# A change to a kernel

A Trainium2 kernel in Tile. Each change is traced through the code before it is run; then its result is given, and at the end why.

## The inputs

From the reference program:

~~~python
D_MODEL = 2048
BATCH = 1
SEQ = 256
DEPTH = 1
GRID_W = 64
EPS = 1e-6
ROPE_THETA = 10000.0
DA_HEADS = 4
DA_HEAD_DIM = 128
DA_WIDTH = DA_HEADS * 2 * DA_HEAD_DIM
Q_BLOCK = 128
NA_HEADS = 8
NA_HEAD_DIM = 128
NA_WIDTH = NA_HEADS * NA_HEAD_DIM
NA_KH_MAX = 8
NA_KW = 16
D_FF = 4 * D_MODEL
N_BRANCHES = 2
IN_SPLITS = [DA_WIDTH, DA_WIDTH, DA_WIDTH, NA_WIDTH, NA_WIDTH, NA_WIDTH, N_BRANCHES * D_MODEL]
IN_COLS = sum(IN_SPLITS)
PE_DIM = 256
MIX_WIDTH = D_MODEL
ML_WIDTH = MIX_WIDTH // 2
ML_HEADS = 4
ML_DV = ML_WIDTH // ML_HEADS
ML_DQK = ML_DV // 2
ML_QK = ML_HEADS * ML_DQK
ML_CONV = 4
ML_CHUNK = 64
HG_WIDTH = MIX_WIDTH - ML_WIDTH
HG_EXPAND = 128
HG_HEADS = HG_WIDTH // HG_EXPAND
HG_DV = HG_WIDTH // HG_HEADS
HG_FDIM = HG_HEADS * HG_EXPAND
HG_CHUNK = 64
SPLIT_SIZES = (ML_QK, ML_QK, ML_WIDTH, ML_WIDTH, ML_WIDTH, ML_HEADS, ML_HEADS,
               HG_FDIM, HG_FDIM, HG_WIDTH, HG_WIDTH)
IN_COLS_2 = sum(SPLIT_SIZES)
_drawn_inputs = setup_inputs
def setup_inputs(seed=0):
    out = dict(first_inputs(seed))
    for name, value in second_inputs(seed + 1).items():
        if name != "x":
            out[name + "_2"] = value
    return out
def setup_inputs(seed=0):
    import zlib
    import numpy as np
    out = dict(_drawn_inputs(seed))
    spreads = {}
    factors = {'na_rpb': 3.279,
     'conv_b_2': 8.0,
     'ml_b_i_2': 64.0,
     'ml_norm_w_2': 8.0,
     'hg_lb_2': 3.043,
     'hg_norm_w_2': 5.051,
     'pe_norm_w_2': 40.51}
    for name, (base, spread) in spreads.items():
        noise = np.random.default_rng([zlib.crc32(name.encode()), seed]).standard_normal(out[name].shape)
        drawn = base * np.exp(spread * noise) if base else spread * noise
        out[name] = __import__('jax').numpy.asarray(drawn.astype(out[name].dtype))
    for name, factor in factors.items():
        out[name] = (out[name] * factor).astype(out[name].dtype)
    return out
~~~

## The kernel

This version passes the check below.

~~~python
import math
from contextlib import ExitStack
import numpy as np
import concourse.bass as bass
import concourse.tile as tile
from concourse import mybir
F32 = mybir.dt.float32
F32R = mybir.dt.float32r
I8 = mybir.dt.int8
I32 = mybir.dt.int32
AF = mybir.ActivationFunctionType
ALU = mybir.AluOpType
AX = mybir.AxisListType
P = 128
T = 256
D = 2048
EPS = 1e-6
SCALE = 128.0 ** -0.5
LAMBDA_INIT = 0.8 - 0.6 * math.exp(0.0)
NEG = -1e30
C_MIX, C_MLP, C_N2, C_PE = 0, 16, 32, 48
C_SUB, C_LAM, C_CW, C_CB, C_LB, C_BIF = 64, 66, 70, 102, 110, 126
C_ML = 134
NCOL = 150
K_ID, K_ONE = 0, 128
NCONST = 256
K_WIN, K_ROPE = 0, 64
NCONST_A = 64 + 2 * T
K_U, K_TRI = 0, 128
NCONST_C = 384
class Acts:
    def __init__(self):
        self.tiles = []
    def both(self, kt):
        return self.tiles[kt // 2][:, kt % 2, :, :].rearrange("p s t -> p (s t)")
    def hi(self, kt, t=None):
        x = self.tiles[kt // 2][:, kt % 2, 0, :]
        return x if t is None else x[:, t * P : (t + 1) * P]
    def lo(self, kt, t=None):
        x = self.tiles[kt // 2][:, kt % 2, 1, :]
        return x if t is None else x[:, t * P : (t + 1) * P]
def body(nc, tc, a, tap=lambda n, x: None):
    with ExitStack() as ctx:
        _body(ctx, nc, tc, a, tap)
def _body(ctx, nc, tc, a, tap):
    V, S, G, TE = nc.vector, nc.scalar, nc.gpsimd, nc.tensor
    def pool(name, bufs=1, psum=False, stack=ctx):
        kw = {"space": bass.MemoryType.PSUM} if psum else {}
        return stack.enter_context(tc.tile_pool(name=name, bufs=bufs, **kw))
    cpool = pool("const")
    rawp = pool("raw", 3)
    wp = pool("wsplit", 4)
    actp = pool("act", 16)
    mmp = pool("mm", 4, True)
    tpp = pool("tp", 2, True)
    atp = pool("at", 2, True)
    uid = [0]
    def nm(s):
        uid[0] += 1
        return f"{s}_{uid[0]}"
    def ps_mm():
        return mmp.tile([P, 512], F32, tag="mm", name=nm("mm"))
    def ps_tp():
        return tpp.tile([P, 512], F32, tag="tp", name=nm("tp"))
    def ps_at():
        return atp.tile([P, 512], F32, tag="at", name=nm("at"))
    def act2():
        return actp.tile([P, 2, 2, T], F32R, tag="act", name=nm("act"))
    last_copy = [None]
    def split_w(r):
        wh = wp.tile([P, 1024], F32R, tag="wh", name=nm("wh"))
        wl = wp.tile([P, 1024], F32R, tag="wl", name=nm("wl"))
        last_copy[0] = S.activation(wh, r, AF.Copy)
        V.tensor_tensor(wl, r, wh.bitcast(F32), ALU.subtract)
        return wh, wl
    def load_unit(src):
        raw = rawp.tile([P, 2048], F32, tag="raw", name=nm("raw"))
        nc.sync.dma_start(raw, src)
        parts = []
        for h in range(2):
            parts.append(split_w(raw[:, h * 1024 : (h + 1) * 1024]))
        return parts
    pending = []
    behind_units = []
    def flush():
        while pending:
            pending.pop(0)()
    def panel(src, acts, nunits, lead=1, after=None):
        ps = [ps_mm(), ps_mm()]
        nk = nunits * 4
        def step(t, kt, parts):
            k = kt % 4
            wh, wl = (w[:, (k % 2) * 512 : (k % 2 + 1) * 512] for w in parts[k // 2])
            h, l = acts.hi(kt, t), acts.lo(kt, t)
            TE.matmul(ps[t], h, wh, start=(kt == 0), stop=False)
            TE.matmul(ps[t], h, wl, start=False, stop=False)
            TE.matmul(ps[t], l, wh, start=False, stop=(kt == nk - 1))
        last = []
        for u in range(nunits):
            with tc.issue_after(after.ins) if u == 0 and after is not None else ExitStack():
                parts = load_unit(src[u])
            if u >= nunits - lead:
                last.append((u, parts))
                continue
            for kt in range(4 * u, 4 * u + 4):
                for t in range(2):
                    step(t, kt, parts)
            if u == 1:
                flush()
            for _ in range(2):
                if behind_units:
                    behind_units.pop(0)()
        for t in range(2):
            for u, parts in last:
                for kt in range(4 * u, 4 * u + 4):
                    step(t, kt, parts)
        return ps
    def chunk_mm(ps, parts, acts, nk, w0=0):
        def wide(kt):
            i = w0 + kt
            w = parts[i // 8][0][:, (i % 8) * P : (i % 8 + 1) * P]
            TE.matmul(ps, w, acts.both(kt), start=(kt == 0), stop=(kt == nk - 1))
        def narrow(kt):
            i = w0 + kt
            w = parts[i // 8][1][:, (i % 8) * P : (i % 8 + 1) * P]
            TE.matmul(ps[:, 0:T], w, acts.hi(kt), start=False, stop=False)
        half = nk // 2
        for kt in range(half):
            wide(kt)
        for kt in range(nk):
            narrow(kt)
        for kt in range(half, nk):
            wide(kt)
    def chunk(src, acts):
        parts = load_unit(src)
        ps = ps_mm()
        chunk_mm(ps, parts, acts, 16)
        flush()
        return ps
    def chunk_pair(src_a, src_b, acts, after):
        with tc.issue_after(after.ins):
            parts = [load_unit(src_a), load_unit(src_b)]
        ps = [ps_mm(), ps_mm()]
        def both(kt, part):
            for i in range(2):
                w = parts[i][kt // 8][part][:, (kt % 8) * P : (kt % 8 + 1) * P]
                if part == 0:
                    TE.matmul(ps[i], w, acts.both(kt), start=(kt == 0), stop=(kt == 15))
                else:
                    TE.matmul(ps[i][:, 0:T], w, acts.hi(kt), start=False, stop=False)
        for kt in range(15):
            both(kt, 0)
            if kt >= 4:
                both(kt - 4, 1)
        for kt in range(11, 16):
            both(kt, 1)
        both(15, 0)
        return ps
    def halves(out, ps, lo):
        with tc.high_priority():
            S.activation(lo, ps[:, T : 2 * T], AF.Copy)
            V.tensor_tensor(out, ps[:, 0:T], lo, ALU.add)
    cst = cpool.tile([P, NCONST], F32, name="cst")
    cols = cpool.tile([P, NCOL], F32, name="cols")
    eps = cpool.tile([P, 1], F32, name="eps")
    one1 = cpool.tile([P, 1], F32, name="one1")
    V.memset(eps, EPS)
    V.memset(one1, 1.0)
    ident = cst[:, K_ID : K_ID + P]
    ones = cst[:, K_ONE : K_ONE + P]
    def col(i):
        return cols[:, i : i + 1]
    small_n = [0]
    def small(w):
        return cpool.tile([P, w], F32, name=nm("s"))
    def rstd(ss, n, dim):
        sd = small(n)
        S.activation(sd, ss, AF.Sqrt, bias=eps, scale=1.0 / dim)
        r = small(n)
        V.reciprocal(r, sd)
        return r
    def load_sqrt(after):
        S.activation(small(1), after, AF.Sqrt)
    def split(acts, kt, src, colscale=None):
        n = src.shape[1]
        if kt // 2 == len(acts.tiles):
            acts.tiles.append(act2())
        tl = acts.tiles[kt // 2]
        if colscale is None:
            h, l = (tl[:, kt % 2 : kt % 2 + n, s, :] for s in range(2))
            last = S.activation(h, src, AF.Copy)
            V.tensor_tensor(l, src, h.bitcast(F32), ALU.subtract)
        else:
            for i in range(n):
                h, l = acts.hi(kt + i), acts.lo(kt + i)
                last = S.activation(h, src[:, i, :], AF.Copy, scale=colscale(kt + i))
                V.scalar_tensor_tensor(l, src[:, i, :], colscale(kt + i), h.bitcast(F32), ALU.mult, ALU.subtract)
        return last
    def split_T(acts, kt0, n, src, colscale=None, wide=False):
        for k in range(0, n, 2):
            tp = (ps_at if wide and k % 4 else ps_tp)().rearrange("p (k t) -> p k t", t=T)
            for i in range(2):
                for t in range(2):
                    TE.transpose(tp[:, i, t * P : (t + 1) * P], src(t)[:, (k + i) * P : (k + i + 1) * P], ident)
            last = split(acts, kt0 + k, tp, colscale)
        return last
    def row_of(r, dst, dg):
        ps = ps_tp()
        for t in range(2):
            V.tensor_scalar(dg[:, t * P : (t + 1) * P], ident, r[:, t : t + 1], None, ALU.mult)
        for t in range(2):
            TE.matmul(ps[:, t * P : (t + 1) * P], ones, dg[:, t * P : (t + 1) * P], start=True, stop=True)
        S.activation(dst, ps[:, 0:T], AF.Copy)
    def sumsq(src, accum, junk, scale=1.0):
        S.activation(junk, src, AF.Square, scale=scale, accum_out=accum)
    xn = Acts()
    stackA = ExitStack()
    gA = pool("gA", 12, stack=stackA)
    tA = pool("tA", 1, stack=stackA)
    def g4A(shape, dt=F32):
        return gA.tile(shape, dt, tag="g4", name=nm("g4"))
    def z2(shape=(P, 512), tag="z", bufs=3, p=None):
        return (p or tA).tile(list(shape), F32, tag=tag, name=nm(tag), bufs=bufs)
    def later(tile_, src, after):
        G.tensor_copy(tile_[0:1, 0:1], after)
        nc.gpsimd.dma_start(tile_, src)
    cols0 = tA.tile([P, 16], F32, name="cols0")
    nc.gpsimd.dma_start(cols0, a["cols"][:, C_MIX : C_MIX + 16])
    S.activation(small(1), one1, AF.Copy)
    xts, raws = [], []
    for g in range(8):
        if g % 2 == 0:
            xts.append(g4A([P, 4, T]))
            raws.append(rawp.tile([P, 2048], F32, tag="raw", name=nm("raw")))
        n = 2 if g == 0 else 1
        for j in range(n):
            k0, k1 = 2 * g + 2 * j // n, 2 * g + 2 * (j + 1) // n
            nc.sync.dma_start(xts[-1][:, k0 % 4 : k0 % 4 + k1 - k0, :], a["xT"][:, k0:k1, :])
            sl = slice(j * 1024 // n, (j + 1) * 1024 // n)
            nc.sync.dma_start(raws[-1][:, g % 2 * 1024 : (g % 2 + 1) * 1024][:, sl], a["w_0"][g][:, sl])
    warm = ps_at()
    zero = tA.tile([P, 512], F32, name="zero", tag="junk", bufs=1)
    V.memset(zero, 0.0)
    for i in range(2):
        TE.matmul(warm, zero[:, 0:P], zero, start=True, stop=True)
    first = [ps_mm() for _ in range(3)] + [ps_at()]
    for g in range(8):
        xn.tiles.append(act2())
        raw = raws[g // 2][:, g % 2 * 1024 : (g % 2 + 1) * 1024]
        wh = wp.tile([P, 1024], F32R, tag="wh", name=nm("wh"))
        wl = wp.tile([P, 1024], F32R, tag="wl", name=nm("wl"))
        n = 2 if g == 0 else 1
        for j in range(2):
            kt = 2 * g + j
            c, h, x = cols0[:, kt : kt + 1], xn.hi(kt), xts[g // 2][:, kt % 4, :]
            S.activation(h, x, AF.Copy, scale=c)
            V.scalar_tensor_tensor(xn.lo(kt), x, c, h.bitcast(F32), ALU.mult, ALU.subtract)
            if j < n:
                sl = slice(j * 1024 // n, (j + 1) * 1024 // n)
                S.activation(wh[:, sl], raw[:, sl], AF.Copy)
                V.tensor_tensor(wl[:, sl], raw[:, sl], wh[:, sl].bitcast(F32), ALU.subtract)
        def mm(j, c, part):
            kt = 2 * g + j
            sl = slice((4 * j + c) * P, (4 * j + c + 1) * P)
            if part == 0:
                TE.matmul(first[c], wh[:, sl], xn.both(kt), start=(kt == 0), stop=(kt == 15))
            else:
                TE.matmul(first[c][:, 0:T], wl[:, sl], xn.hi(kt), start=False, stop=False)
        if g < 7:
            for j in range(2):
                for part in range(2):
                    for c in range(4):
                        mm(j, c, part)
        else:
            for c in range(4):
                for j, part in ((0, 0), (0, 1), (1, 1), (1, 0)):
                    mm(j, c, part)
        if g == 1:
            there = xn.hi(2 * g)[0:1, 0:1].bitcast(F32)
            cstA = tA.tile([P, NCONST_A], F32, name="cstA")
            later(cstA, a["constsA"], there)
    rope_q = cstA[:, K_ROPE : K_ROPE + 2 * T].rearrange("p (s t) -> p s t", t=T)
    def rope_chunk(ps, dst, tabs):
        z, sw, lo = (z2([P, T], "z") for _ in range(3))
        halves(z, ps, lo)
        for i in range(2):
            S.activation(sw[64 * i : 64 * i + 64], z[64 - 64 * i : 128 - 64 * i], AF.Copy)
        G.tensor_tensor(sw, sw, tabs[:, 1, :], ALU.mult)
        V.tensor_tensor(z, z, tabs[:, 0, :], ALU.mult)
        V.tensor_tensor(dst, z, sw, ALU.add)
    w_q = a["w_q"]
    qaT = [g4A([P, 4, T]) for _ in range(2)]
    ss1 = small(8)
    for c in range(8):
        rope_chunk(first[c] if c < 4 else chunk(w_q[c - 4], xn), qaT[c // 4][:, c % 4, :], rope_q)
        if c == 0:
            later(cols, a["cols"], qaT[0][0:1, 0, 0:1])
            later(cst, a["consts"], qaT[0][0:1, 0, 0:1])
        if c >= 4:
            i = c - 4
            xp = g4A([P, 2, 512])
            G.tensor_copy(xp[0:1, 0, 0:1], qaT[0][0:1, i, 0:1])
            nc.sync.dma_start(xp, a["x"][:, :, i * 512 : (i + 1) * 512])
            with tc.issue_after(last_copy[0].ins):
                for t in range(2):
                    sumsq(xp[:, t, :], ss1[:, t * 4 + i : t * 4 + i + 1], z2([P, 512], "junk", 1))
    ss1r = small(2)
    V.tensor_reduce(ss1r, ss1.rearrange("p (t i) -> p t i", i=4), AX.X, ALU.add)
    r1 = rstd(ss1r, 2, D)
    r1s = small(2)
    V.tensor_scalar(r1s, r1, SCALE, None, ALU.mult)
    w_k = [chunk(w_q[4 + c], xn) for c in range(3)]
    r1row = tA.tile([P, T], F32, name="r1row")
    row_of(r1, r1row, z2([P, 512], "junk", 1))
    rope_k = tA.tile([P, 2, T], F32, name="rope_k")
    G.tensor_tensor(rope_k, rope_q, r1row.unsqueeze(1).to_broadcast([P, 2, T]), ALU.mult)
    lam_pr = small(2)
    V.tensor_tensor(lam_pr, cols[:, C_LAM : C_LAM + 2], cols[:, C_LAM + 2 : C_LAM + 4], ALU.mult)
    lam_ps = ps_at()
    TE.matmul(lam_ps[:, 0:2], ones, lam_pr, start=True, stop=True)
    lam_e = small(2)
    S.activation(lam_e, lam_ps[:, 0:2], AF.Exp)
    neglam = small(1)
    V.tensor_scalar(neglam, lam_e[:, 1:2], lam_e[:, 0:1], LAMBDA_INIT, ALU.subtract, ALU.subtract)
    def v_panels(src, acts, r, alloc, after=None):
        vt = [alloc([P, 1024]) for _ in range(2)]
        for p in range(2):
            ps = panel(src[p], acts, 4, 1, after if p == 0 else None)
            for t in range(2):
                S.activation(vt[t][:, p * 512 : (p + 1) * 512], ps[t], AF.Copy, scale=r[:, t : t + 1])
        return vt
    kaT = [g4A([P, 4, T]) for _ in range(2)]
    for c in range(8):
        rope_chunk(w_k[c] if c < 3 else chunk(w_q[4 + c], xn), kaT[c // 4][:, c % 4, :], rope_k)
    w_v = a["w_v"]
    va = v_panels(w_v[0:2], xn, r1, g4A)
    oa = Acts()
    ss_a = small(8)
    o_raw = [g4A([P, 2, 2, T]) for _ in range(2)]
    for h in range(4):
        pT_ps = ps_tp().rearrange("p (k t) -> p k t", t=T)
        for q in range(2):
            sc = ps_at().rearrange("p (c k) -> p c k", k=T)
            for c in range(2):
                i = (2 * h + c) % 4
                TE.matmul(sc[:, c, :], qaT[h // 2][:, i, q * P : (q + 1) * P], kaT[h // 2][:, i, :], start=True, stop=True)
            nmx = small(2)
            V.tensor_reduce(nmx, sc, AX.X, ALU.max, negate=True)
            V.tensor_scalar(nmx, nmx, r1s[:, q : q + 1], None, ALU.mult)
            e = z2([P, 2, T], "e", 2)
            sm = small(2)
            for c in range(2):
                S.activation(e[:, c, :], sc[:, c, :], AF.Exp, bias=nmx[:, c : c + 1], scale=r1s[:, q : q + 1], accum_out=sm[:, c : c + 1])
            rs = small(2)
            V.reciprocal(rs, sm)
            c1 = small(1)
            V.tensor_tensor(c1, rs[:, 1:2], neglam, ALU.mult)
            V.tensor_scalar(e[:, 0, :], e[:, 0, :], rs[:, 0:1], None, ALU.mult)
            pr = z2([P, T], "p", 2)
            V.scalar_tensor_tensor(pr, e[:, 1, :], c1, e[:, 0, :], ALU.mult, ALU.add)
            for k in range(2):
                TE.transpose(pT_ps[:, k, q * P : (q + 1) * P], pr[:, k * P : (k + 1) * P], ident)
        pT = z2([P, 2, T], "pT", 2)
        S.activation(pT, pT_ps, AF.Copy)
        o_ps = ps_at().rearrange("p (q v) -> p q v", v=T)
        for q in range(2):
            for k in range(2):
                TE.matmul(o_ps[:, q, :], pT[:, k, q * P : (q + 1) * P], va[k][:, h * T : (h + 1) * T], start=(k == 0), stop=(k == 1))
        S.activation(o_raw[h // 2][:, h % 2, :, :], o_ps, AF.Copy)
        for q in range(2):
            sumsq(o_raw[h // 2][:, h % 2, q, :], ss_a[:, 2 * h + q : 2 * h + q + 1], z2([P, T], "p", 2))
    rs_a = rstd(ss_a, 8, T)
    for h in range(4):
        on_t = []
        for q in range(2):
            z = z2([P, T], "p", 2)
            V.tensor_scalar(z, o_raw[h // 2][:, h % 2, q, :], rs_a[:, 2 * h + q : 2 * h + q + 1], 1.0 - LAMBDA_INIT, ALU.mult, ALU.mult)
            on_t.append(z)
        split_T(oa, 2 * h, 2, lambda t: on_t[t], lambda kt: col(C_SUB + kt % 2))
    qnT = [g4A([P, 4, T]) for _ in range(2)]
    knT = [g4A([P, 4, T]) for _ in range(2)]
    for c in range(8):
        halves(qnT[c // 4][:, c % 4, :], chunk(w_q[12 + c], xn), z2([P, T], "z"))
    for c in range(8):
        d = knT[c // 4][:, c % 4, :]
        halves(d, chunk(w_q[20 + c], xn), z2([P, T], "z"))
        G.tensor_tensor(d, d, r1row, ALU.mult)
    vn = v_panels(w_v[2:4], xn, r1, g4A)
    on = Acts()
    win = cstA[:, K_WIN : K_WIN + 64]
    for h in range(8):
        bias = tA.tile([P, 6, 64], F32, tag="bias", name=nm("bias"), bufs=4)
        G.tensor_copy(bias[0:1, 0, 0:1], qaT[1][0:1, 3, 0:1])
        nc.gpsimd.dma_start(bias, a["rpb"][:, 6 * h : 6 * h + 6, :])
        G.tensor_tensor(bias, bias, win.unsqueeze(1).to_broadcast([P, 6, 64]), ALU.add)
        sc = ps_at().rearrange("p (q k) -> p q k", k=T)
        for q in range(2):
            TE.matmul(sc[:, q, :], qnT[h // 4][:, h % 4, q * P : (q + 1) * P], knT[h // 4][:, h % 4, :], start=True, stop=True)
        s2 = z2([P, 2, T], "e", 2)
        for q in range(2):
            u0 = 2 - 2 * q
            V.scalar_tensor_tensor(
                s2[:, q, :], sc[:, q, :], r1s[:, q : q + 1], bias[:, u0 : u0 + 4, :].rearrange("p u c -> p (u c)"),
                ALU.mult, ALU.add,
            )
        nmx = small(2)
        V.tensor_reduce(nmx, s2, AX.X, ALU.max, negate=True)
        sm = small(2)
        for q in range(2):
            S.activation(s2[:, q, :], s2[:, q, :], AF.Exp, bias=nmx[:, q : q + 1], accum_out=sm[:, q : q + 1])
        rs = small(2)
        V.reciprocal(rs, sm)
        pT_ps = ps_tp().rearrange("p (k t) -> p k t", t=T)
        for q in range(2):
            V.tensor_scalar(s2[:, q, :], s2[:, q, :], rs[:, q : q + 1], None, ALU.mult)
            for k in range(2):
                TE.transpose(pT_ps[:, k, q * P : (q + 1) * P], s2[:, q, k * P : (k + 1) * P], ident)
        pT = z2([P, 2, T], "pT", 2)
        S.activation(pT, pT_ps, AF.Copy)
        o_ps = ps_at()[:, 0:T]
        for k in range(2):
            TE.matmul(o_ps, vn[k][:, h * P : (h + 1) * P], pT[:, k, :], start=(k == 0), stop=(k == 1))
        split(on, h, o_ps.unsqueeze(1))
    gates = [g4A([P, 4, T]) for _ in range(8)]
    for c in range(32):
        g = gates[c // 4][:, c % 4, :]
        halves(g, chunk(w_q[28 + c], xn), z2([P, T], "z"))
        G.tensor_tensor(g, g, r1row, ALU.mult)
        if c % 4 == 3:
            S.activation(gates[c // 4], gates[c // 4], AF.Sigmoid)
    mixed = Acts()
    for c in range(16):
        parts = load_unit(a["w_br"][c])
        ps = [ps_mm(), ps_mm()]
        for b, acts in enumerate((oa, on)):
            g = gates[4 * b + c // 4][:, c % 4, :]
            z, lo = z2([P, T], "zm", 4), z2([P, T], "z")
            chunk_mm(ps[b], parts, acts, 8, 8 * b)
            halves(z, ps[b], lo)
            G.tensor_tensor(g, g, z, ALU.mult)
        ga, gb = gates[c // 4][:, c % 4, :], gates[4 + c // 4][:, c % 4, :]
        V.tensor_tensor(ga, ga, gb, ALU.add)
        split(mixed, c, ga.unsqueeze(1))
    stackA.close()
    resp = pool("res")
    ee = [resp.tile([P, D], F32, name=f"ee{t}") for t in range(2)]
    res = [resp.tile([P, D], F32, name=f"res{t}") for t in range(2)]
    stackB = ExitStack()
    accp = pool("acc", 1, stack=stackB)
    tB = pool("tB", 1, stack=stackB)
    wrow = accp.tile([P, D], F32, name="wrow")
    yw = [accp.tile([P, D], F32, name=f"yw{t}") for t in range(2)]
    for t in range(2):
        nc.gpsimd.dma_start(res[t], a["x"][:, t, :])
    nc.gpsimd.dma_start(wrow, a["rows"][0:1, 0:D].to_broadcast([P, D]))
    pT = accp.tile([P, 2, T], F32, name="pT")
    nc.gpsimd.dma_start(pT, a["pT"])
    pa = Acts()
    pa.tiles.append(accp.tile([P, 2, 2, T], F32R, name="pa"))
    split(pa, 0, pT)
    def embed(u, parts):
        for c in range(2):
            ps = [ps_mm(), ps_mm()]
            for k in range(2):
                wh, wl = (w[:, c * 512 : (c + 1) * 512] for w in parts[k])
                for t in range(2):
                    h, l = pa.hi(k, t), pa.lo(k, t)
                    TE.matmul(ps[t], h, wh, start=(k == 0), stop=False)
                    TE.matmul(ps[t], h, wl, start=False, stop=False)
                    TE.matmul(ps[t], l, wh, start=False, stop=(k == 1))
            for t in range(2):
                o = (2 * u + c) * 512
                S.activation(ee[t][:, o : o + 512], ps[t], AF.Copy)
    def sum_rstd(ss, t, more=None):
        s2 = small(1)
        V.tensor_reduce(s2, ss[:, 4 * t : 4 * t + 4], AX.X, ALU.add)
        r = rstd(s2, 1, D)
        if more is not None:
            V.tensor_tensor(r, r, more[:, t : t + 1], ALU.mult)
        return r
    def post_norm(acts, cbase, r):
        first = None
        with tc.high_priority():
            for p in range(4):
                sl = slice(p * 512, (p + 1) * 512)
                for t in range(2):
                    update = V.scalar_tensor_tensor(res[t][:, sl], yw[t][:, sl], r[t], res[t][:, sl], ALU.mult, ALU.add)
                first = update if p == 0 else first
        last = None
        with tc.high_priority():
            for p in range(4):
                sl = slice(p * 512, (p + 1) * 512)
                last = split_T(acts, 4 * p, 4, lambda t: res[t][:, sl], lambda kt: col(cbase + kt), True)
        return first, last
    def next_rstd(out, junk):
        ssn = small(8)
        for p in range(4):
            sl = slice(p * 512, (p + 1) * 512)
            with tc.issue_after(last_copy[0].ins):
                for t in range(2):
                    sumsq(res[t][:, sl], ssn[:, t * 4 + p : t * 4 + p + 1], junk())
            yield
        s2n, sd = small(2), small(2)
        V.tensor_reduce(s2n, ssn.rearrange("p (t i) -> p t i", i=4), AX.X, ALU.add)
        S.activation(sd, s2n, AF.Sqrt, bias=eps, scale=1.0 / D)
        V.reciprocal(out, sd)
        yield
    ss_y = small(8)
    ry = []
    for p in range(4):
        sl = slice(p * 512, (p + 1) * 512)
        ps = panel(a["w_out"][p], mixed, 4, 2 if p == 3 else 1)
        for t in range(2):
            if p == 3:
                load_sqrt(ss_y[:, t * 4 + 2 : t * 4 + 3])
            with tc.high_priority() if p == 3 else ExitStack():
                sumsq(ps[t], ss_y[:, t * 4 + p : t * 4 + p + 1], z2([P, 512], "junk", 1, tB))
                V.tensor_tensor(yw[t][:, sl], ps[t], wrow[:, sl], ALU.mult)
                if p == 3:
                    ry.append(sum_rstd(ss_y, t))
    parts = load_unit(a["w_pe"][0])
    h2 = Acts()
    first, last = post_norm(h2, C_MLP, ry)
    embed(0, parts)
    up_first = chunk_pair(a["w_up"][0], a["w_up"][1], h2, first)
    r2 = small(2)
    r2_steps = next_rstd(r2, lambda: z2([P, 512], "junk", 1, tB))
    nc.gpsimd.dma_start(wrow, a["rows"][0:1, D : 2 * D].to_broadcast([P, D]))
    r2q = small(2)
    ss_d = small(8)
    rd = []
    for qt in range(4):
        u = Acts()
        for c in range(16):
            ps = up_first[c] if qt == 0 and c < 2 else chunk(a["w_up"][16 * qt + c], h2)
            if qt == 0 and 4 <= c < 9:
                next(r2_steps)
                if c == 8:
                    V.tensor_tensor(r2q, r2, r2, ALU.mult)
            z, lo = z2([P, T], "zu", 4, tB), z2([P, T], "z", 3, tB)
            halves(z, ps, lo)
            V.scalar_tensor_tensor(z, z, 0.0, z, ALU.max, ALU.mult)
            split(u, c, z.unsqueeze(1))
        for p in range(4):
            sl = slice(p * 512, (p + 1) * 512)
            ps = panel(a["w_down"][qt * 4 + p], u, 4, 2 if qt == 3 and p == 3 else 1)
            for t in range(2):
                end = qt == 3 and p == 3
                if end:
                    load_sqrt(ss_d[:, t * 4 + 2 : t * 4 + 3])
                with tc.high_priority() if end else ExitStack():
                    if qt == 0:
                        S.activation(yw[t][:, sl], ps[t], AF.Copy)
                    else:
                        V.tensor_tensor(yw[t][:, sl], yw[t][:, sl], ps[t], ALU.add)
                    if qt == 3:
                        sumsq(yw[t][:, sl], ss_d[:, t * 4 + p : t * 4 + p + 1], z2([P, 512], "junk", 1, tB), r2q[:, t : t + 1])
                    if end:
                        rd.append(sum_rstd(ss_d, t, r2q))
                    if qt == 3:
                        (V if end else G).tensor_tensor(yw[t][:, sl], yw[t][:, sl], wrow[:, sl], ALU.mult)
    parts = load_unit(a["w_pe"][1])
    u2 = Acts()
    first, last = post_norm(u2, C_N2, rd)
    embed(1, parts)
    stackB.close()
    stackC = ExitStack()
    gC = pool("gC", 7, stack=stackC)
    tC = pool("tC", 1, stack=stackC)
    def g4C(shape, dt=F32):
        return gC.tile(shape, dt, tag="g4", name=nm("g4"))
    def zC(shape=(P, 512), tag="z", bufs=2):
        return tC.tile(list(shape), F32, tag=tag, name=nm(tag), bufs=bufs)
    w_in2 = a["w_in2"]
    cstC = tC.tile([P, NCONST_C], F32, name="cstC")
    nc.gpsimd.dma_start(cstC, a["constsC"])
    lmask = tC.tile([P, 8, P], I8, name="lmask")
    lmask4 = g4C([P, 8, P], I32)
    gw = small(128)
    later(gw, a["w_if"], res[0][0:1, 0:1])
    nc.gpsimd.dma_start(lmask4, a["lmask"])
    G.tensor_copy(lmask, lmask4)
    lmax = small(8)
    V.tensor_tensor(lmax, cols[:, C_LB : C_LB + 8], cols[:, C_LB + 8 : C_LB + 16], ALU.max)
    le = small(16)
    for i in range(2):
        V.tensor_tensor(le[:, 8 * i : 8 * i + 8], cols[:, C_LB + 8 * i : C_LB + 8 * i + 8], lmax, ALU.subtract)
    S.activation(le, le, AF.Exp)
    lb, omlb = small(8), small(8)
    lsum = small(8)
    V.tensor_tensor(lsum, le[:, 0:8], le[:, 8:16], ALU.add)
    V.reciprocal(lsum, lsum)
    V.tensor_tensor(lb, le[:, 0:8], lsum, ALU.mult)
    V.tensor_scalar(omlb, lb, -1.0, 1.0, ALU.mult, ALU.add)
    gwp = tC.tile([P, 256], F32R, name="gwp")
    w_q2 = a["w_q2"]
    r3 = small(2)
    r3_steps = next_rstd(r3, zC)
    for i in range(5):
        behind_units.append(lambda: next(r3_steps))
    hi_v = v_panels(w_in2[0:2], u2, r3, lambda s: actp.tile(s, F32, tag="act", name=nm("hi")), first)
    r3row = tC.tile([P, T], F32, name="r3row")
    row_of(r3, r3row, zC())
    o_hg = []
    ss_h = small(16)
    def hgrn_group(g):
        f, kk, q = g4C([P, 4, T]), g4C([P, 4, T]), g4C([P, 4, T])
        for i in range(4):
            h = 4 * g + i
            z = zC([P, T], "zf", 2)
            halves(z, chunk(w_q2[8 * g + i], u2), zC([P, T], "zl", 1))
            G.tensor_tensor(z, z, r3row, ALU.mult)
            S.activation(f[:, i, :], z, AF.Sigmoid)
            S.activation(kk[:, i, :], z, AF.Sigmoid, scale=-1.0)
            V.tensor_scalar(f[:, i, :], f[:, i, :], omlb[:, h : h + 1], lb[:, h : h + 1], ALU.mult, ALU.add)
            V.tensor_scalar(kk[:, i, :], kk[:, i, :], omlb[:, h : h + 1], None, ALU.mult)
        for i in range(4):
            halves(q[:, i, :], chunk(w_q2[8 * g + 4 + i], u2), zC([P, T], "zl", 1))
        A = tC.tile([P, 3, 4, P], F32, tag="A", name=nm("A"), bufs=1)
        G.memset(A[:, 0:2], 0.0)
        def level(l):
            for blk in range(2):
                b0 = blk * P
                ps = ps_at().rearrange("p (h t) -> p h t", t=P)
                if l == 6:
                    for h in range(4):
                        TE.matmul(ps[0:64, h, 64:P], kk[:, h, b0 : b0 + 64], q[:, h, b0 + 64 : b0 + P], start=True, stop=True)
                    V.tensor_copy(A[0:64, blk, :, 64:P], ps[0:64, :, 64:P])
                    continue
                if l == 7:
                    for h in range(4):
                        TE.matmul(ps[:, h, :], kk[:, h, b0 : b0 + P], q[:, h, b0 : b0 + P], start=True, stop=True)
                    V.copy_predicated(A[:, blk], lmask[:, l, :].unsqueeze(1).to_broadcast([P, 4, P]), ps)
                    continue
                b = 1 << l
                n = 64 // b
                def later_half(x):
                    return x.rearrange("p (n two b) -> p n two b", two=2, b=b)[:, :, 1, :]
                ps = ps.rearrange("p h t -> p (h t)")[:, 0:T].rearrange("p (h n b) -> p h n b", h=4, b=b)
                for h in range(4):
                    TE.matmul(ps[:, h], kk[:, h, b0 : b0 + P], later_half(q[:, h, b0 : b0 + P]), start=True, stop=True)
                V.copy_predicated(
                    A[:, blk].rearrange("p h (n two b) -> p h n two b", two=2, b=b)[:, :, :, 1, :],
                    later_half(lmask[:, l, :]).unsqueeze(1).to_broadcast([P, 4, n, b]),
                    ps,
                )
        level(7)
        V.tensor_tensor(q, q, f, ALU.mult)
        tot = f.rearrange("p h t -> p (h t)")
        for l in range(7):
            b = 1 << l
            n = 1024 // (2 * b)
            level(l)
            qv = q.rearrange("p h t -> p (h t)").rearrange("p (n two b) -> p n two b", two=2, b=b)
            kv = kk.rearrange("p h t -> p (h t)").rearrange("p (n two b) -> p n two b", two=2, b=b)
            tv = tot.rearrange("p (n two) -> p n two", two=2)
            tl = tv[:, :, 0:1].to_broadcast([P, n, b])
            tr = tv[:, :, 1:2].to_broadcast([P, n, b])
            V.tensor_tensor(qv[:, :, 1, :], qv[:, :, 1, :], tl, ALU.mult)
            V.tensor_tensor(kv[:, :, 0, :], kv[:, :, 0, :], tr, ALU.mult)
            if l < 6:
                nt = zC([P, 512 >> (l % 2)], f"tot{l % 2}", 1)[:, 0:n]
                V.tensor_tensor(nt, tv[:, :, 0], tv[:, :, 1], ALU.mult)
                tot = nt
        ps = ps_at().rearrange("p (h t) -> p h t", t=P)
        for h in range(4):
            TE.matmul(ps[:, h, :], kk[:, h, 0:P], q[:, h, P:T], start=True, stop=True)
        S.activation(A[:, 2], ps, AF.Copy)
        o = g4C([P, 2, 512])
        for t in range(2):
            ps = ps_at()
            for h in range(4):
                hs = slice((4 * g + h) * P, (4 * g + h + 1) * P)
                po = ps[:, h * P : (h + 1) * P]
                if t == 0:
                    TE.matmul(po, A[:, 0, h, :], hi_v[0][:, hs], start=True, stop=True)
                else:
                    TE.matmul(po, A[:, 2, h, :], hi_v[0][:, hs], start=True, stop=False)
                    TE.matmul(po, A[:, 1, h, :], hi_v[1][:, hs], start=False, stop=True)
            S.activation(o[:, t, :], ps, AF.Copy, scale=r3[:, t : t + 1])
            sq = zC()
            G.tensor_tensor(sq, o[:, t, :], o[:, t, :], ALU.mult)
            V.tensor_reduce(
                ss_h[:, t * 8 + 4 * g : t * 8 + 4 * g + 4], sq.rearrange("p (h v) -> p h v", v=P), AX.X, ALU.add
            )
        o_hg.append(o)
    hgrn_group(0)
    hgrn_group(1)
    cq = [g4C([P, 4, T]) for _ in range(2)]
    for p in range(2):
        cin = g4C([P, 4, T + 3])
        G.memset(cin[:, :, 0:3], 0.0)
        for i in range(4):
            c = 4 * p + i
            z = zC([P, T], "zf", 2)
            halves(z, chunk(w_q2[16 + c], u2), zC([P, T], "zl", 1))
            V.tensor_tensor(cin[:, i, 3 : 3 + T], z, r3row, ALU.mult)
            d = cq[p][:, i, :]
            S.activation(d, cin[:, i, 0:T], AF.Identity, bias=col(C_CB + c), scale=col(C_CW + c * 4))
            for k in range(1, 4):
                V.scalar_tensor_tensor(d, cin[:, i, k : k + T], col(C_CW + c * 4 + k), d, ALU.mult, ALU.add)
        for i in range(2):
            sg = zC()
            dv = cq[p][:, 2 * i : 2 * i + 2, :].rearrange("p h t -> p (h t)")
            S.activation(sg, dv, AF.Sigmoid)
            G.tensor_tensor(dv, dv, sg, ALU.mult)
    qT, kT = cq
    gw4 = gw.rearrange("p (b c) -> p b c", c=32)
    gh, gl = (gwp.rearrange("p (b s c) -> p b s c", s=2, c=32)[:, :, i, :] for i in range(2))
    S.activation(gh, gw4, AF.Copy)
    V.tensor_tensor(gl, gw4, gh.bitcast(F32), ALU.subtract)
    fold = small(8)[0:40]
    V.tensor_tensor(fold, ident[0:40, 0:8], ident[0:40, 32:40], ALU.add)
    gps = ps_at()
    gate = tC.tile([P, 2, 8], F32, name="gate")
    for kt in range(16):
        c0 = kt // 4 * 64 + kt % 4 * 8
        TE.matmul(gps[0:40, :], gwp[:, c0 : c0 + 40], u2.both(kt), start=(kt == 0), stop=(kt == 15))
    grow = actp.tile([P, 1024], F32, tag="act", name=nm("grow"))[0:40, 0:512]
    with tc.high_priority():
        S.activation(grow, gps[0:40, :], AF.Copy)
    def s8():
        return small(8).rearrange("p (t h) -> p t h", h=4)
    fpre = gate[:, :, 4:8]
    ipre = gate[:, :, 0:4]
    ab, lf, mn, Bc, aj, fl = (s8() for _ in range(6))
    mrows_all = g4C([P, 2 * (P + T) + T])
    mrows = mrows_all[0:4]
    mrow_all = mrows_all[:, 2 * (P + T) :]
    G.memset(mrow_all, 0.0)
    rows = [mrows[:, i * (P + T) : (i + 1) * (P + T)] for i in range(2)]
    mrow = mrows[:, 2 * (P + T) :]
    for i in range(2):
        G.memset(rows[i][:, 0:P], -3.0e38)
    def log_f():
        gtp = ps_tp()
        for t in range(2):
            o = gtp[:, t * 8 : t * 8 + 8]
            for i in range(2):
                TE.matmul(o, grow[:, i * T + t * P : i * T + (t + 1) * P], fold, start=(i == 0), stop=(i == 1))
        for t in range(2):
            o = gtp[:, t * 8 : t * 8 + 8]
            V.scalar_tensor_tensor(gate[:, t, :], o, r3[:, t : t + 1], cols[:, C_BIF : C_BIF + 8], ALU.mult, ALU.add)
        S.activation(ab, fpre, AF.Abs)
        S.activation(ab, ab, AF.Exp, scale=-1.0)
        S.activation(ab, ab, AF.Ln, bias=one1)
        V.tensor_scalar(mn, fpre, 0.0, None, ALU.min)
        V.tensor_tensor(lf, mn, ab, ALU.subtract)
    def sums_f():
        Bp = ps_at()
        U = cstC[:, K_U : K_U + P]
        TE.matmul(Bp[:, 0:4], U, lf[:, 0, :], start=True, stop=True)
        TE.matmul(Bp[:, 4:8], ones, lf[:, 0, :], start=True, stop=False)
        TE.matmul(Bp[:, 4:8], U, lf[:, 1, :], start=False, stop=True)
        V.tensor_copy(Bc, Bp[:, 0:8].rearrange("p (t h) -> p t h", h=4))
        V.tensor_tensor(aj, ipre, Bc, ALU.subtract)
        rp = ps_at()
        for t in range(2):
            TE.transpose(rp[0:4, t * P : (t + 1) * P], aj[:, t, :], ident)
        V.tensor_copy(rows[0][:, P:], rp[0:4, 0:T])
        for i in range(8):
            s = 1 << i
            src, dst = rows[i % 2], rows[(i + 1) % 2]
            V.tensor_tensor(dst[:, P:], src[:, P:], src[:, P - s : P + T - s], ALU.max)
        V.tensor_scalar(mrow, rows[0][:, P:], 0.0, None, ALU.max)
    vx = [g4C([P, 4, 257]) for _ in range(2)]
    for t in range(2):
        G.memset(vx[t][:, :, 256:257], 1.0)
    for p in range(2):
        pending.append((log_f, sums_f)[p])
        ps = panel(w_in2[2 + p], u2, 4)
        for t in range(2):
            S.activation(
                vx[t][:, 2 * p : 2 * p + 2, 0:256], ps[t].rearrange("p (h v) -> p h v", v=256), AF.Copy,
                scale=r3[:, t : t + 1],
            )
    num = [actp.tile([P, 1024], F32, tag="act", name=nm("num")) for _ in range(2)]
    dm, ss_m = s8(), s8()
    tri2 = cstC[:, K_TRI : K_TRI + T]
    for h in range(4):
        mb = ps_tp()[:, 0:T]
        TE.matmul(mb, ident[:, h : h + 1].to_broadcast([P, P]), mrow_all, start=True, stop=True)
        sp = ps_at()
        TE.matmul(sp[:, 0:T], kT[:, h, 0:P], qT[:, h, :], start=True, stop=True)
        TE.matmul(sp[:, T : T + P], kT[:, h, P:T], qT[:, h, P:T], start=True, stop=True)
        e = zC()
        V.tensor_tensor(e[:, 0:T], tri2, mb, ALU.subtract)
        V.tensor_tensor(e[:, T : T + P], tri2[:, 0:P], mb[:, P:T], ALU.subtract)
        S.activation(e[:, 0:T], e[:, 0:T], AF.Exp, bias=aj[:, 0, h : h + 1])
        S.activation(e[:, T : T + P], e[:, T : T + P], AF.Exp, bias=aj[:, 1, h : h + 1])
        V.scalar_tensor_tensor(e[:, 0 : T + P], sp[:, 0 : T + P], SCALE, e[:, 0 : T + P], ALU.mult, ALU.mult)
        for t in range(2):
            np_ = ps_at()[:, 0:257]
            if t == 0:
                TE.matmul(np_, e[:, 0:P], vx[0][:, h, :], start=True, stop=True)
            else:
                TE.matmul(np_, e[:, P:T], vx[0][:, h, :], start=True, stop=False)
                TE.matmul(np_, e[:, T : T + P], vx[1][:, h, :], start=False, stop=True)
            S.activation(num[t][:, h * 256 : (h + 1) * 256], np_[:, 0:256], AF.Copy)
            S.activation(dm[:, t, h : h + 1], np_[:, 256:257], AF.Abs)
            sumsq(num[t][:, h * 256 : (h + 1) * 256], ss_m[:, t, h : h + 1], zC([P, 256], "zl", 1))
    mp = ps_at()
    for t in range(2):
        TE.transpose(mp[:, t * 4 : t * 4 + 4], mrow[:, t * P : (t + 1) * P], ident[0:4, 0:4])
    V.tensor_tensor(fl, mp[:, 0:8].rearrange("p (t h) -> p t h", h=4), Bc, ALU.add)
    S.activation(fl, fl, AF.Exp, scale=-1.0)
    V.tensor_tensor(dm, dm, fl, ALU.max)
    V.tensor_tensor(dm, dm, dm, ALU.mult)
    V.tensor_scalar(dm, dm, EPS * 256.0, None, ALU.mult)
    V.tensor_tensor(ss_m, ss_m, dm, ALU.add)
    sd = s8()
    S.activation(sd, ss_m, AF.Sqrt, scale=1.0 / 256.0)
    rm = s8()
    V.reciprocal(rm, sd)
    rh = rstd(ss_h, 16, P)
    y = Acts()
    so = [actp.tile([P, 1024], F32, tag="act", name=nm("so")) for _ in range(2)]
    for p in range(2):
        ps = panel(w_in2[4 + p], u2, 4)
        sl = slice(p * 512, (p + 1) * 512)
        for t in range(2):
            S.activation(so[t][:, sl], ps[t], AF.Sigmoid, scale=r3[:, t : t + 1])
    for p in range(2):
        ps = panel(w_in2[6 + p], u2, 4)
        sl = slice(p * 512, (p + 1) * 512)
        for t in range(2):
            sz = zC()
            S.activation(sz, ps[t], AF.Sigmoid, scale=r3[:, t : t + 1])
            V.scalar_tensor_tensor(sz, ps[t], r3[:, t : t + 1], sz, ALU.mult, ALU.mult)
            G.tensor_tensor(so[t][:, sl], so[t][:, sl], sz, ALU.mult)
            for h in (2 * p, 2 * p + 1):
                hs = slice(h * 256, (h + 1) * 256)
                V.scalar_tensor_tensor(so[t][:, hs], num[t][:, hs], rm[:, t, h : h + 1], so[t][:, hs], ALU.mult, ALU.mult)
        pending.append(lambda p=p, sl=sl: split_T(y, 4 * p, 4, lambda t: so[t][:, sl], lambda kt: col(C_ML + kt)))
    for g in range(2):
        o = o_hg[g]
        for t in range(2):
            ov = o[:, t, :].rearrange("p (h v) -> p h v", v=P)
            rb = rh[:, t * 8 + 4 * g : t * 8 + 4 * g + 4].unsqueeze(2).to_broadcast([P, 4, P])
            G.tensor_tensor(ov, ov, rb, ALU.mult)
    for p in range(2):
        ps = panel(w_in2[8 + p], u2, 4)
        o = o_hg[p]
        for t in range(2):
            sg = zC()
            S.activation(sg, ps[t], AF.Sigmoid, scale=r3[:, t : t + 1])
            V.scalar_tensor_tensor(sg, ps[t], r3[:, t : t + 1], sg, ALU.mult, ALU.mult)
            V.tensor_tensor(o[:, t, :], o[:, t, :], sg, ALU.mult)
        pending.append(lambda p=p, o=o: split_T(y, 8 + 4 * p, 4, lambda t: o[:, t, :], lambda kt: col(C_ML + kt)))
    flush()
    stackC.close()
    stackD = ExitStack()
    eD = pool("eD", 1, stack=stackD)
    tD = pool("tD", 1, stack=stackD)
    wfin = eD.tile([P, D], F32, name="wfin")
    nc.gpsimd.dma_start(wfin, a["rows"][0:1, 2 * D : 3 * D].to_broadcast([P, D]))
    h3 = Acts()
    ss4 = small(8)
    for p in range(4):
        sl = slice(p * 512, (p + 1) * 512)
        ps = panel(a["w_out2"][p], y, 4)
        for t in range(2):
            V.tensor_tensor(res[t][:, sl], res[t][:, sl], ps[t], ALU.add)
        pending.append(lambda p=p, sl=sl: split_T(h3, 4 * p, 4, lambda t: res[t][:, sl], lambda kt: col(C_PE + kt)))
        for t in range(2):
            sumsq(res[t][:, sl], ss4[:, t * 4 + p : t * 4 + p + 1], z2([P, 512], "junk", 1, tD))
    s24 = small(2)
    V.tensor_reduce(s24, ss4.rearrange("p (t i) -> p t i", i=4), AX.X, ALU.add)
    r4 = rstd(s24, 2, D)
    flush()
    ss5 = small(16)
    def gate_in(p, t, i, ps):
        sl = slice(p * 512 + i * T, p * 512 + (i + 1) * T)
        g = z2([P, T], p=tD, tag="g", bufs=6)
        S.activation(g, ps[:, i * T : (i + 1) * T], AF.Sigmoid, scale=r4[:, t : t + 1])
        if p == 3 and i == 1:
            load_sqrt(g[:, 0:1])
        gated = z2([P, T], p=tD, tag="g", bufs=6)
        V.tensor_tensor(gated, g, ee[t][:, sl], ALU.mult)
        V.tensor_tensor(res[t][:, sl], res[t][:, sl], gated, ALU.add)
        sumsq(res[t][:, sl], ss5[:, t * 8 + 2 * p + i : t * 8 + 2 * p + i + 1], z2([P, T], "junk", 1, tD))
        if not (p == 3 and t == 1):
            G.tensor_tensor(res[t][:, sl], res[t][:, sl], wfin[:, sl], ALU.mult)
    def finish(t):
        s25 = small(1)
        V.tensor_reduce(s25, ss5[:, t * 8 : t * 8 + 8], AX.X, ALU.add)
        r5 = rstd(s25, 1, D)
        if t == 0:
            S.activation(small(1), r5, AF.Sigmoid)
        sl = [slice(p * 512, (p + 1) * 512) for p in range(4)]
        out = a["out"][:, t, :]
        if t == 0:
            for p in range(4):
                V.tensor_scalar(res[t][:, sl[p]], res[t][:, sl[p]], r5, None, ALU.mult)
            nc.sync.dma_start(out, res[t])
        else:
            for p in range(2):
                S.activation(res[t][:, sl[p]], res[t][:, sl[p]], AF.Copy, scale=r5)
                nc.scalar.dma_start(out[:, sl[p]], res[t][:, sl[p]])
            V.tensor_scalar(res[t][:, sl[2]], res[t][:, sl[2]], r5, None, ALU.mult)
            nc.sync.dma_start(out[:, sl[2]], res[t][:, sl[2]])
            V.scalar_tensor_tensor(res[t][:, sl[3]], res[t][:, sl[3]], r5, wfin[:, sl[3]], ALU.mult, ALU.mult)
            nc.sync.dma_start(out[:, sl[3]], res[t][:, sl[3]])
    for p in range(4):
        ps = panel(a["w_pg"][p], h3, 4, 2 if p == 3 else 1)
        for t in range(2):
            for i in range(2):
                gate_in(p, t, i, ps[t])
            if p == 3:
                finish(t)
    stackD.close()
def _pack(w, kper=4, cols=512):
    k, c = w.shape
    w = w.reshape(k // (P * kper), kper, P, c // cols, cols).transpose(3, 0, 2, 1, 4)
    return np.ascontiguousarray(w).reshape(c // cols, k // (P * kper), P, kper * cols)
def _packc(w):
    k, c = w.shape
    w = w.reshape(k // P, P, c // P, P).transpose(2, 1, 0, 3)
    return np.ascontiguousarray(w).reshape(c // P, P, k)
def _consts():
    f = np.float32
    j = np.arange(P)[:, None]
    t = np.arange(P)[None, :]
    c = np.zeros((P, NCONST), f)
    c[:, K_ID : K_ID + P] = np.eye(P)
    c[:, K_ONE : K_ONE + P] = 1.0
    ca = np.zeros((P, NCONST_A), f)
    q = np.arange(P)[:, None] % 64
    k = np.arange(64)[None, :]
    start = np.clip(q - 8, 0, 48)
    ca[:, K_WIN : K_WIN + 64] = np.where((k >= start) & (k < start + 16), 0.0, NEG)
    inv = f(1.0) / (f(10000.0) ** (np.arange(0, 128, 2, dtype=f) / f(128)))
    ang = np.arange(T, dtype=f)[:, None] * inv[None, :].astype(f)
    ca[:, K_ROPE : K_ROPE + T] = np.tile(np.cos(ang).T, (2, 1))
    ca[:, K_ROPE + T : K_ROPE + 2 * T] = np.concatenate([-np.sin(ang).T, np.sin(ang).T])
    cc = np.zeros((P, NCONST_C), f)
    cc[:, K_U : K_U + P] = j <= t
    cc[:, K_TRI : K_TRI + P] = np.where(j > t, NEG, 0.0)
    m = np.zeros((P, 8, P), np.int32)
    for l in range(7):
        m[:, l] = ((t >> l) & 1 == 1) & ((t >> l) == (j >> l) + 1)
    m[:, 7] = j == t
    return c, ca, cc, m
def prep(i):
    f = lambda n: np.asarray(i[n])
    d = {}
    x = f("x")[0]
    d["x"] = np.ascontiguousarray(x.reshape(2, P, D).transpose(1, 0, 2))
    d["xT"] = np.ascontiguousarray(x.reshape(T, 16, P).transpose(2, 1, 0))
    w1 = f("w_in")[0]
    d["w_0"] = np.ascontiguousarray(w1[:, 0:512].reshape(8, 2, P, 512).transpose(0, 2, 1, 3)).reshape(8, P, 1024)
    d["w_q"] = np.concatenate([_packc(w1[:, s:e]) for s, e in ((512, 2048), (3072, 5120), (6144, 10240))])
    d["w_v"] = np.concatenate([_pack(w1[:, s:e]) for s, e in ((2048, 3072), (5120, 6144))])
    d["w_br"] = np.concatenate([_packc(f("w_branch_a")[0]), _packc(f("w_branch_b")[0])], axis=2)
    d["w_out"] = _pack(f("w_out")[0])
    d["w_up"] = _packc(f("w_up")[0])
    wd = f("w_down")[0]
    d["w_down"] = np.concatenate([_pack(wd[q * 2048 : (q + 1) * 2048]) for q in range(4)])
    w2 = f("w_in_2")[0]
    o = np.cumsum([0, 512, 512, 1024, 1024, 1024, 4, 4, 1024, 1024, 1024, 1024])
    mq, mv, mo, mz = o[0], o[2], o[3], o[4]
    hq, hf, hi, hg = o[7], o[8], o[9], o[10]
    sec = [(hf, 512), (hq, 512), (hf + 512, 512), (hq + 512, 512), (mq, 1024)]
    d["w_q2"] = np.concatenate([_packc(w2[:, s : s + n]) for s, n in sec])
    d["w_in2"] = np.concatenate([_pack(w2[:, s : s + 1024]) for s in (hi, mv, mo, mz, hg)])
    d["w_if"] = np.ascontiguousarray(w2[:, o[5] : o[7]].reshape(16, P, 8).transpose(1, 0, 2)).reshape(P, 128)
    d["w_out2"] = _pack(f("w_out_2")[0])
    d["w_pg"] = _pack(f("w_pg_2")[0])
    d["w_pe"] = _pack(f("w_pe_2")[0], 2, 1024)[:, 0]
    d["pT"] = np.ascontiguousarray(f("p_2")[0, 0].reshape(T, 2, P).transpose(2, 1, 0))
    cc = lambda v: v.reshape(-1, P).T
    cw = f("conv_w_2")[0].reshape(4, 8, P).transpose(2, 1, 0).reshape(P, 32)
    d["cols"] = np.ascontiguousarray(np.concatenate([
        cc(f("norm_mix_pre")[0]), cc(f("norm_mlp_pre")[0]), cc(f("norm_w_2")[0]), cc(f("pe_norm_w_2")[0]),
        cc(f("subln_w")[0]), cc(f("lam_q1")[0]), cc(f("lam_q2")[0]), cc(f("lam_k1")[0]), cc(f("lam_k2")[0]),
        cw, cc(f("conv_b_2")[0]), cc(f("hg_lb_2")[0]), cc(f("hg_lb_2")[1]),
        np.tile(f("ml_b_i_2"), (P, 1)), np.tile(f("ml_b_f_2"), (P, 1)),
        cc(f("ml_norm_w_2")[0]), cc(f("hg_norm_w_2")[0]),
    ], axis=1))
    d["rows"] = np.concatenate([
        f("norm_mix_post")[0], f("norm_mlp_post")[0], f("final_norm_w_2"),
    ])[None, :]
    rp = f("na_rpb")[0]
    s = (np.arange(P) // 64)[:, None, None]
    c = (np.arange(P) % 64)[:, None, None]
    u = np.arange(6)[None, :, None]
    k = np.arange(64)[None, None, :]
    dr = u - 2 - s + 7
    dc = np.clip(k - c + 15, 0, 30)
    b = rp[:, dr, dc]
    d["rpb"] = np.ascontiguousarray(b.transpose(1, 0, 2, 3)).reshape(P, 48, 64)
    d["consts"], d["constsA"], d["constsC"], d["lmask"] = _consts()
    return d
def kernel(**inputs):
    import concourse.bacc as bacc
    from concourse.bass_utils import run_bass_kernel_spmd
    arrays = prep(inputs)
    nc = bacc.Bacc("TRN2", target_bir_lowering=False, num_devices=1)
    aps = {n: nc.dram_tensor(f"in_{n}", v.shape, mybir.dt.from_np(v.dtype), kind="ExternalInput").ap() for n, v in arrays.items()}
    aps["out"] = nc.dram_tensor("out_0", (P, 2, D), F32, kind="ExternalOutput").ap()
    with tile.TileContext(nc) as tc:
        body(nc, tc, aps)
    r = run_bass_kernel_spmd(nc, [{f"in_{n}": v for n, v in arrays.items()}], core_ids=[0])
    out = np.asarray(r.results[0]["out_0"])
    return np.ascontiguousarray(out.transpose(1, 0, 2)).reshape(1, T, D)
~~~

## The check

Each version is built for the chip and then run in the instruction-level simulator with its race detector on. The run must end, and the outputs must be finite and agree with the reference within bounds. A version can fail by a data race, a semaphore race, a deadlock, NaN or inf, wrong values, a read of memory that it has not written, or a refusal by the build. The simulator fills memory that was never written with NaN and refuses most reads of bytes that still belong to an earlier tile. Tile gives a tile its slot at its first write; tiles of one tag take their slots in the order in which the code first writes them, while other ready work may be reordered; a deadlock over slots is found when the kernel is built.

## Change 1, to the kernel above

~~~diff
--- before.py
+++ after.py
@@ -108,7 +108,7 @@
             if u == 1:
                 flush()
             for _ in range(2):
-                if behind_units:
+                if behind_units and u >= 1:
                     behind_units.pop(0)()
         for t in range(2):
             for u, parts in last:
@@ -225,7 +225,7 @@
         G.tensor_copy(tile_[0:1, 0:1], after)
         nc.gpsimd.dma_start(tile_, src)
     cols0 = tA.tile([P, 16], F32, name="cols0")
-    nc.gpsimd.dma_start(cols0, a["cols"][:, C_MIX : C_MIX + 16])
+    nc.scalar.dma_start(cols0, a["cols"][:, C_MIX : C_MIX + 16])
     S.activation(small(1), one1, AF.Copy)
     xts, raws = [], []
     for g in range(8):
@@ -300,7 +300,7 @@
             i = c - 4
             xp = g4A([P, 2, 512])
             G.tensor_copy(xp[0:1, 0, 0:1], qaT[0][0:1, i, 0:1])
-            nc.sync.dma_start(xp, a["x"][:, :, i * 512 : (i + 1) * 512])
+            nc.gpsimd.dma_start(xp, a["x"][:, :, i * 512 : (i + 1) * 512])
             with tc.issue_after(last_copy[0].ins):
                 for t in range(2):
                     sumsq(xp[:, t, :], ss1[:, t * 4 + i : t * 4 + i + 1], z2([P, 512], "junk", 1))
~~~

### Trace

1. The hunks, in order.
   - Hunk 1: in `panel`, the pop of `behind_units` gains the condition `u >= 1`. It touches the list of deferred callables, hence whatever they write: `ssn`, `s2n`, `sd`, `r3` and the `sumsq` scratch from `zC`.
   - Hunk 2: the load of `cols0` ([P, 16] F32, tag by name, pool `tA`) moves from the gpsimd to the scalar queue.
   - Hunk 3: the load of `xp` ([P, 2, 512] F32, tag `g4`, 12 slots) moves from the sync to the gpsimd queue, for c = 4..7.

2. Hunk 1: who fills the list? Only one place appends: `for i in range(5): behind_units.append(lambda: next(r3_steps))`. The next call is `hi_v = v_panels(w_in2[0:2], u2, r3, ...)`. Earlier panels find the list empty, so the condition cannot alter them.

3. What does each of the five calls emit? `next_rstd(r3, zC)` loops over p = 0..3, emits two `sumsq` per trip and yields. Calls 1 to 4 therefore fill all 8 columns of `ssn`. Only call 5 passes the loop and emits `V.tensor_reduce(s2n, ...)`, the Sqrt activation and `V.reciprocal(out, sd)`, where `out` is `r3`. No other line writes `r3 = small(2)`.

4. How many calls run in panel 0? `panel(src[p], acts, 4, 1, ...)` gives nunits = 4, lead = 1.
   - Before the change: u = 0 pops 2, u = 1 pops 2, and u = 2 pops the fifth and finds the list empty. u = 3 meets `if u >= nunits - lead:` and leaves by `continue`. All five run.
   - After: u = 0 pops none. u = 1 pops calls 1 and 2, and u = 2 pops calls 3 and 4. u = 3 still leaves by `continue` before the pops. Four run, one stays.

5. What comes next in program order? `panel` emits the last unit's matmuls and returns. `v_panels` then emits, for p = 0 and t = 0 and 1, `S.activation(vt[t][:, p * 512 : (p + 1) * 512], ps[t], AF.Copy, scale=r[:, t : t + 1])` with `r` = `r3`. Call 5 is popped only in panel 1, at u = 1, after those two instructions have been traced. So the scale operand reads `r3[:, 0:1]` and `r3[:, 1:2]` before any write to that tile exists.

6. Could Tile order the later reciprocal ahead of the read? Tile tracks dependencies by the access history in traced order. Here the read is traced first and the write after it, so the only possible edge is write after read, which keeps the reciprocal behind. Reordering of ready work cannot mend this, and the suspicion stands on every schedule. `small` gives each tile a fresh name in `cpool`, so no earlier tile of that tag has left values there. The slot is also given at the first write, which has not happened at the read. Whichever tool sees it first, the fault is a read of an unwritten tile.

7. Would the values be harmless if the run went on? Unwritten bytes are NaN in the simulator, and `hi_v` columns 0..511 would carry them into `TE.matmul(po, A[:, 0, h, :], hi_v[0][:, hs], ...)`. NaN follows from the same read, but comes later than it. Panel 1's evacuation follows call 5 and is sound, as are `row_of(r3, ...)` and later uses.

8. Hunk 2: is the scalar queue legal for this load? It is a plain F32 copy with no cast; the Trainium skill's DMA page allows plain copies from ACT as HWDGE. First readers are `S.activation(h, x, AF.Copy, scale=c)` and the `V.scalar_tensor_tensor` with `c`. Both name `cols0`, so Tile adds the completion wait even though the ACT queue itself does not order a DMA's completion. This closes.

9. Hunk 3: `G.tensor_copy(xp[0:1, 0, 0:1], ...)` is the first write of `xp`, then the DMA overwrites the whole tile. Does being on one queue lose the order? Both write `xp`, so Tile holds a tracked write-after-write dependency and does not rely on the queue. The `sumsq` reads follow the DMA by name. Source and destination are both F32, so SWDGE takes the copy. `xp` is still first written by the same `tensor_copy`, so the order of first writes under `g4` is unchanged. Closed.

10. Weighing. Hunks 2 and 3 change only the issuing queue. Hunk 1 removes two pop chances from panel 0, leaving 4 for 5 calls, so the scale of panel 0's evacuation is read before its only writer. This is certain on every schedule. The expected first failure is the unwritten read of `r3`; NaN downstream ranks second, and a build-time complaint about a tile without a slot third.

Verdict before the run: it reads memory that it has not written, or goes out of bounds (chance of passing: 2 in 100).

### Result

The version read memory that it had not written, or went out of bounds.

~~~text
RuntimeError: Attempt to read data for sbuf tensor s_2071_11793 (id: 1818) accessed memory that's uninitialized
~~~

## Trying a fix

Steps 4 and 5 found this fault. The `s` in `s_2071_11793` (id 1818) fits a tile from `small`, so it is likely `r3`, uninitialized when panel 0 is evacuated. Five calls need five pops at u = 1 and 2; three per unit keeps `u >= 1`.

~~~diff
--- before.py
+++ after.py
@@ -108,5 +108,5 @@
             if u == 1:
                 flush()
-            for _ in range(2):
+            for _ in range(3):
                 if behind_units and u >= 1:
                     behind_units.pop(0)()
~~~

Panel 0 now runs calls 1 to 3 at u = 1 and calls 4 and 5 at u = 2, so the reciprocal into `r3` is traced before both evacuations. The calls keep their order, and other panels find the list empty. The `sumsq` scratch from `zC` shares two slots and each is released after its own instruction, so a slot deadlock is unlikely. A fault hidden behind hunks 2 or 3 is the remaining risk, and it is small. Chance of passing: 94 in 100.

The patched version passed the check.

The run confirms that five calls traced inside panel 0, before its evacuation, clear the refused read; it does not test hunk 2 or 3 alone, and the patched version was not run on a chip. The patch cures the fault and keeps `u >= 1`. It gives up the even spread of two calls per unit, as u = 1 now takes three. Draining the list after the loop over `u` in `panel` would also serve.

## Why change 1 failed

Dependencies follow traced order: a write traced after a read can only be held behind it, so a deferred writer must be popped before its first reader is traced. The rule comes from the code and the message. Before the change, the pops at u = 0 protected the read. A chip would be harmed: the scale would be whatever bytes lay there, giving wrong `hi_v` columns; not run on a chip.

The trace in hindsight. Steps 4 and 5 decided it.

Step 6 is true in "gives each tile a fresh name in `cpool`, so no earlier tile of that tag has left values there", but that speaks only of tiles of that tag; it is no proof about the bytes of the slot. The read is of an unwritten tile either way.

The result settles that the build went through and the read was refused at run time, ahead of any NaN report. The patched version keeps the changes that steps 8 and 9 closed, which supports those closings in the simulator, though no run tested either alone.

To carry over. When a change limits where a deferred list is drained, count the drain chances before the first reader of the last callable's output, and do not count loop trips that leave by `continue` before the drain.
